# A change to a kernel

A Trainium2 kernel in Tile. Each change is traced through the code before it is run; then its result is given, and at the end why.

## The inputs

From the reference program:

~~~python
D_MODEL = 1024
BATCH = 1
SEQ = 512
DEPTH = 2
N_MIXERS = 2
BLOCK_Q = 128
EPS = 1e-6
FOX_HEADS = 16
FOX_HEAD_DIM = D_MODEL // FOX_HEADS
FOX_IN = 3 * D_MODEL + FOX_HEADS
FORGET_BIAS_INIT = 3.0
MLA_HEADS = 16
MLA_Q_RANK = 384
MLA_KV_RANK = 256
MLA_NOPE_DIM = 64
MLA_ROPE_DIM = 32
MLA_V_DIM = 64
MLA_QK_DIM = MLA_NOPE_DIM + MLA_ROPE_DIM
MLA_IN = MLA_Q_RANK + MLA_KV_RANK + MLA_ROPE_DIM
ROPE_THETA = 10000.0
N_GROUPS = 4
EXPERTS_PER_GROUP = 4
N_EXPERTS = N_GROUPS * EXPERTS_PER_GROUP
TOP_K_IN_GROUP = 2
D_EXPERT = 256
N_FOX_LAYERS = (DEPTH + 1) // 2
N_MLA_LAYERS = DEPTH // 2
DEPTH_2 = 1
CHUNK = 64
MIX_WIDTH = D_MODEL
CONV_WIDTH = MIX_WIDTH // 2
CONV_KSIZE = 31
RW_WIDTH = MIX_WIDTH - CONV_WIDTH
RW_HEAD_DIM = 64
RW_HEADS = RW_WIDTH // RW_HEAD_DIM
LORA_W = 64
LORA_A = 64
LORA_G = 128
RW_PROJ = 3 * RW_WIDTH + LORA_W + LORA_A + LORA_G
IN_PROJ = 2 * CONV_WIDTH + RW_PROJ
PEER_HEADS = 8
PEER_NKEYS = 128
PEER_TOPK = 16
PEER_QDIM = 256
LN_EPS = 1e-5
def setup_inputs(seed=0):
    out = dict(first_inputs(seed))
    for name, value in second_inputs(seed + 1).items():
        if name != "x":
            out[name + "_2"] = value
    return out
def setup_inputs(seed=0):
    import zlib
    import numpy as np
    out = dict(_drawn_inputs(seed))
    spreads = {}
    factors = {'b_ada': 3.082,
     'mix_norm': 7.409,
     'ffn_norm': 3.352,
     'fox_q_norm': 7.809,
     'fox_k_norm': 8.0,
     'mla_q_lat_norm': 8.0,
     'mla_kv_lat_norm': 8.0,
     'mla_q_norm': 8.0,
     'mla_k_norm': 8.0,
     'moe_b_grp': 8.0,
     'moe_b_rt': 8.0,
     'cond_b_2': 5.15,
     'conv_b_2': 8.0,
     'conv_ln_g_2': 55.103,
     'conv_ln_b_2': 200.0,
     'rw_w2_2': 38.852,
     'rw_a0_2': 8.0,
     'rw_kk_2': 61.047,
     'rw_ka_2': 35.507,
     'rw_rk_2': 4.498,
     'rw_lnx_g_2': 64.0,
     'rw_lnx_b_2': 200.0,
     'ln1_b_2': 2.804,
     'ln2_b_2': 2.781}
    for name, (base, spread) in spreads.items():
        noise = np.random.default_rng([zlib.crc32(name.encode()), seed]).standard_normal(out[name].shape)
        drawn = base * np.exp(spread * noise) if base else spread * noise
        out[name] = __import__('jax').numpy.asarray(drawn.astype(out[name].dtype))
    for name, factor in factors.items():
        out[name] = (out[name] * factor).astype(out[name].dtype)
    return out
~~~

## The kernel

This version passes the check below. Parts that the changes do not touch are left out, as marked.

~~~python
import contextlib
import functools
import concourse.bass as bass
import concourse.tile as tile
from concourse import mybir
from concourse.masks import make_identity
F32 = mybir.dt.float32
F32R = mybir.dt.float32r
BF16 = mybir.dt.bfloat16
I32 = mybir.dt.int32
U32 = mybir.dt.uint32
AF = mybir.ActivationFunctionType
OP = mybir.AluOpType
AX = mybir.AxisListType
PSUM = bass.MemoryType.PSUM
NEG = -1.0e30
CAP = 104
T = 512
D = 1024
class Net:
# ... lines 21 to 27 stand in the diff
        self.wp = ec(tc.tile_pool(name="wstream", bufs=1))
        self.xp = ec(tc.tile_pool(name="resid", bufs=1))
        self.sm = ec(tc.tile_pool(name="small", bufs=2))
        self.dram = ec(tc.tile_pool(name="dram", bufs=1, space=bass.MemoryType.DRAM))
        self.ps_acc = ec(tc.tile_pool(name="ps_acc", bufs=1, space=PSUM))
        self.ps = None
        self.consts()
    def psum(self, tag, bufs, shape=(128, 512), name=None):
        pool = self.ps_acc if tag == "acc" else self.ps
        return pool.tile(list(shape), F32, tag=tag, bufs=bufs, name=name or tag)
    def psum_pool(self, name):
        return self.tc.tile_pool(name=name, bufs=1, space=PSUM, reuse_waits="tile")
    def consts(self):
        nc, cp = self.nc, self.cp
        self.ident = cp.tile([128, 128], F32, name="ident")
        make_identity(nc, self.ident)
        self.ident_b = cp.tile([128, 128], BF16, name="ident_b")
        nc.vector.tensor_copy(self.ident_b, self.ident)
# ... lines 46 to 53 left out
        self.before = cp.tile([128, 128], BF16, name="before")
        nc.gpsimd.affine_select(self.before, self.ones_b, pattern=[[1, 128]], base=0, channel_multiplier=-1,
                                compare_op=OP.is_gt, fill=0.0)
# ... lines 57 to 62 left out
        self.tok = cp.tile([128, 2, 4, 2], F32, name="tok")
        for k in range(2):
            for j, base in enumerate((0, k * T - (1 << 20))):
                nc.gpsimd.iota(self.tok[:, k, :, j], pattern=[[128, 4]], base=base, channel_multiplier=1,
# ... lines 67 to 71 left out
    def wtile(self, tag, dt):
        k = self.turn[tag] = self.turn.get(tag, 0) + 1
        n = self.extra.get(tag, 0) if self.more else 0
        if n and k % (n + 4) >= 4:
            return self.more.tile([128, 1024], dt, tag=tag + "x", bufs=n, name=tag)
        return self.wp.tile([128, 1024], dt, tag=tag, bufs=4, name=tag)
    def raw(self, src):
        w = src.shape[-1]
        r = self.wtile("wraw", F32)
        self.nc.sync.dma_start(out=r[:, :w], in_=src)
        return r
    def weight(self, src, w=1024, eng=None):
        nc = self.nc
        eng = eng or nc.vector
        r = self.raw(src)
# ... lines 87 to 89 left out
        with self.tc.issue_after(hold) if hold else contextlib.nullcontext():
            nc.scalar.activation(hi[:, :w], r[:, :w], AF.Copy)
        self.low = eng.tensor_tensor(lo[:, :w], r[:, :w], hi[:, :w].bitcast(F32), op=OP.subtract).ins
        return hi, lo
    def mm3(self, out, l, r, start, stop):
        mm = self.nc.tensor.matmul
        mm(out=out, lhsT=l[0], rhs=r[0], start=start, stop=False)
        mm(out=out, lhsT=l[0], rhs=r[1], start=False, stop=False)
        mm(out=out, lhsT=l[1], rhs=r[0], start=False, stop=stop)
    def small(self, shape, name, dt=F32, bufs=2):
        return self.sm.tile(list(shape), dt, tag=name, bufs=bufs, name=name)
    def rsqrt(self, x, n, name, bufs=2):
        nc = self.nc
        p = x.shape[0]
# ... lines 104 to 106 left out
        V = nc.vector
        V.tensor_scalar(t, x.bitcast(I32), 1, None, op0=OP.arith_shift_right)
        V.tensor_scalar(y.bitcast(I32), t, -1, 0x5F3759DF, op0=OP.mult, op1=OP.add)
        for _ in range(3):
# ... lines 111 to 128 left out
        ps = self.psum("misc", 1)
# ... lines 130 to 138 left out
        row = self.wp.tile([128, 1024], F32, tag="wraw", bufs=4, name="ada_row")[:, :512]
        nc.scalar.activation(row, ps, AF.Copy)
        pt = self.psum("tr", 2)
# ... lines 142 to 148 left out
    def step(self, n):
        for _ in range(n):
            next(self.aside)
# ... lines 152 to 156 left out
    def col_sum(self, x, n, pool, square, acc=None):
        nc = self.nc
        V = nc.vector
# ... lines 160 to 162 left out
        st = self.psum("misc", 1)
# ... lines 164 to 166 left out
    def chunk_sum(self, x, n, pool, square):
        nc = self.nc
        V = nc.vector
        w = x.shape[-1]
        acc = pool.tile([128, w], F32, tag="n_acc", bufs=2, name="n_acc")
# ... lines 172 to 177 left out
        else:
            for c in range(n):
# ... lines 180 to 185 left out
                last = acc if c else t
# ... lines 187 to 196 left out
    def rms(self, x, pool, acc=None):
        k = x.shape[-1] // 128
        st = self.col_sum(x, 8, pool, True, acc)
# ... lines 200 to 202 left out
    def modulate(self, x, r, a, sh, h, pool):
        nc = self.nc
        n = x.shape[-1]
        rb = self.psum("acc", 2)
# ... lines 207 to 216 left out
        self.nc.vector.scalar_tensor_tensor(a, sc, 1.0, gain, op0=OP.add, op1=OP.mult)
        return a
    def rms_mod(self, x, gain, sc, sh, hp, pool, tiles=((0, 512),)):
# ... lines 220 to 226 left out
    def head(self, prep, o, pt, pool):
        nc = self.nc
        score, vh, vl = prep()
        yield
        pth, ptl = pt
        ps = {}
# ... lines 233 to 244 left out
        def turn(i):
# ... lines 246 to 273 left out
    def heads(self, quart, oT, pool):
        nc = self.nc
        ready, run, pt = [], [], []
        for k in range(1):
            pt.append([pool.tile([128, 13, 128], F32R, name=f"pt{k}{n}") for n in "hl"])
# ... lines 279 to 285 left out
        more = fill()
        while not ready:
            next(more)
        for head in range(16):
            r0 = (head % 2) * 64
            run.append(self.head(ready.pop(0), oT[r0:r0 + 64, head // 2, :], pt[head % len(pt)], pool))
            last = head == 15
# ... lines 293 to 301 left out
    def fox_cum(self, h, keep, pool):
        nc, A = self.nc, self.A
# ... lines 304 to 314 left out
        xf = pool.tile([16, 512], F32, name="f_x")
# ... lines 316 to 319 left out
        nc.scalar.activation(ex, ab, AF.Exp, scale=-1.0)
# ... lines 321 to 323 left out
        nc.vector.scalar_tensor_tensor(lf, xf, 0.0, ln, op0=OP.min, op1=OP.subtract)
        pt = self.psum("tr", 2)
# ... lines 326 to 341 left out
        for r in range(3):
# ... lines 343 to 349 left out
            if r < 2:
                nxt = pool.tile([16, 512], F32, tag="f_r", bufs=2, name="f_r")
# ... lines 352 to 354 left out
    def fox_heads(self, h, cum, oT, pool):
        nc, A = self.nc, self.A
# ... lines 357 to 361 left out
        def quart(quart, ready):
# ... lines 363 to 383 left out
            vh = pool.tile([128, 4, 256], F32R, tag="v_h", bufs=2, name="v_h")
# ... lines 385 to 393 left out
        def prep(quart, hh, qk, vh, vl):
            st = []
# ... lines 396 to 429 left out
        per = 1024 // n
# ... lines 431 to 458 left out
        nc, A = self.nc, self.A
        V = nc.vector
# ... lines 461 to 491 left out
        eng.tensor_tensor(t[0], x1, c, op=OP.mult)
        eng.tensor_tensor(t[1], x2, s, op=OP.mult)
        eng.tensor_tensor(t[2], x1, s, op=OP.mult)
        eng.tensor_tensor(t[3], x2, c, op=OP.mult)
        eng.tensor_tensor(x1, t[0], t[1], op=OP.subtract)
        eng.tensor_tensor(x2, t[2], t[3], op=OP.add)
    def mla(self, h, cs, pool, pre):
        nc, A = self.nc, self.A
        V = nc.vector
# ... lines 501 to 545 left out
        nc, A = self.nc, self.A
        V = nc.vector
# ... lines 548 to 614 left out
        V = self.nc.vector
        m = pool.tile([128, n], F32, name=name + "_m")
        V.tensor_reduce(m, x, axis=AX.X, op=OP.max)
# ... lines 618 to 621 left out
        V.tensor_reduce(f, e, axis=AX.X, op=OP.max)
# ... lines 623 to 625 left out
        nc, A = self.nc, self.A
# ... lines 627 to 633 left out
        V = nc.vector
        wr, br = loads
        keep = self.keep = stack.enter_context(self.pool("e_l", "right"))
# ... lines 637 to 639 left out
        acc = keep.tile([128, 512], F32, name="e_acc")
        pl = self.psum("S", 2)
        pt = self.psum("S", 2)
# ... lines 643 to 664 left out
    def moe_route(self, r, keep, pool):
        nc, A = self.nc, self.A
        V = nc.vector
        _, _, pt, br = self.begun
# ... lines 669 to 674 left out
        ge = pool.tile([128, 4, 4], F32, name="ge")
# ... lines 676 to 678 left out
        V.tensor_reduce(gs, ge, axis=AX.X, op=OP.add)
# ... lines 680 to 685 left out
        V.scalar_tensor_tensor(ig, o1, NEG, ig, op0=OP.mult, op1=OP.add)
        m2, o2 = self.first_max(ig, 4, 4, pool, "e2")
        dm = pool.tile([128, 4], F32, name="dm")
        V.tensor_tensor(dm, m2, m1, op=OP.subtract)
        nc.scalar.activation(dm, dm, AF.Exp)
        den = pool.tile([128, 4], F32, name="den")
        V.scalar_tensor_tensor(den, dm, 1.0, gs, op0=OP.add, op1=OP.mult)
# ... lines 693 to 720 left out
        V.tensor_reduce(pos, mf, axis=AX.X, op=OP.add)
# ... lines 722 to 728 left out
        V = nc.vector
        io = pool.tile([128, CAP], F32, tag="l_io", name=f"io{b}")
        nc.gpsimd.iota(io, pattern=[[1, CAP]], base=CAP * b, channel_multiplier=0, allow_small_or_imprecise_dtypes=True)
        at = pool.tile([128, 8, CAP], F32, tag="l_at", name=f"at{b}")
        V.tensor_tensor(at, io[:, None, :].to_broadcast([128, 8, CAP]), pos[:, :, None].to_broadcast([128, 8, CAP]),
                        op=OP.is_equal)
        ps = self.psum("pv", 1)
# ... lines 736 to 745 left out
    def moe_rows(self, hf, pool, dram, name):
        nc = self.nc
        rows = dram.tile([T, D], F32, name=name)
# ... lines 749 to 760 left out
    def moe_block(self, l, e, lists, rows, y, pool, first=False):
        nc, A = self.nc, self.A
        tok, row, wt = lists[0][:, 0, e:e + 1], lists[0][:, 1, e:e + 1], lists[1][:, e:e + 1]
        V = nc.vector
# ... lines 765 to 779 left out
        pa = self.psum("acc", 2)[:CAP]
# ... lines 781 to 788 left out
        sg = pool.tile([CAP, 256], F32, tag="sg", bufs=2, name="sg")
        nc.scalar.activation(sg, pa[:, :256], AF.Silu)
        hd = pool.tile([CAP, 256], F32, tag="hd", bufs=2, name="hd")
        V.scalar_tensor_tensor(hd, sg, wt, pa[:, 256:], op0=OP.mult, op1=OP.mult)
        yield
        pt = self.psum("tr", 2)
# ... lines 795 to 801 left out
        py = [self.psum("S", 2)[:CAP] for _ in range(2)]
# ... lines 803 to 829 left out
    def moe_layer(self, l, x, gain, mod):
        nc = self.nc
        V = nc.vector
        dram = self.dram
        keep = self.keep
        self.extra = dict(wraw=12, whi=3, wlo=3)
        with self.pool("e_w", "right") as self.more:
            for t in ("wraw", "whi", "wlo"):
                self.turn[t] = 3
            with self.pool("e_h") as p:
                acc, a, _, _ = self.begun
# ... lines 841 to 848 left out
                rows = self.moe_rows(h, p, dram, f"rows{l}")
# ... lines 850 to 872 left out
    def pool(self, name, side=None):
        return self.tc.tile_pool(name=name, bufs=1, reuse_waits="tile", **({"side": side} if side else {}))
# ... lines 875 to 899 left out
    def center(self, x, n, out, pool, eps, t0=0, w=T):
        nc = self.nc
        V = nc.vector
# ... lines 903 to 905 left out
        st = self.col_sum(x[:, 0:n, e], n, pool, False)
# ... lines 907 to 915 left out
        st = self.col_sum(out[:, 0:n, e], n, pool, True)
# ... lines 917 to 919 left out
        rb = self.psum("misc", 1)
        self.bcast_cols(rb, r, k)
        return rb[:, :w]
    def adaln(self, x, sc, sh, xc, h, pool, tiles=((0, 512),)):
        nc = self.nc
        a = self.small([128, 8], "n_a")
        nc.vector.tensor_scalar(a, sc, 1.0, None, op0=OP.add)
        hi, lo = h
        for t0, w in tiles:
            e = slice(t0, t0 + w)
            rb = self.center(x, 8, xc, pool, 1e-5, t0, w)
            for c in range(8):
                nc.vector.scalar_tensor_tensor(xc[:, c, e], xc[:, c, e], a[:, c:c + 1], rb, op0=OP.mult, op1=OP.mult)
                self.spread(xc[:, c, e], sh[:, c:c + 1], hi[:, c, e], lo[:, c, e], c)
    def post_ln(self, x, g, b, pool):
        nc = self.nc
        rb = self.center(x, 8, x, pool, 1e-5)
        for c in range(8):
            nc.vector.scalar_tensor_tensor(x[:, c, :], x[:, c, :], g[:, c:c + 1], rb, op0=OP.mult, op1=OP.mult)
            nc.scalar.activation(x[:, c, :], x[:, c, :], AF.Identity, bias=b[:, c:c + 1])
    def proj_feat(self, src, h, n=T, eng=None):
        w = self.weight(src, eng=eng)
        ps = self.psum("acc", 2)
        for kd in range(8):
            e = slice(kd * 128, (kd + 1) * 128)
            self.mm3(ps[:, :n], (w[0][:, e], w[1][:, e]), (h[0][:, kd, :n], h[1][:, kd, :n]), kd == 0, kd == 7)
        return ps[:, :n]
    def load_cols(self, pool, name):
        a = self.A[name]
        t = pool.tile(list(a.shape), F32, name=name)
        self.nc.scalar.dma_start(out=t, in_=a)
        return t
    def shift_mix(self, ps, mu, om, out):
        nc = self.nc
        nc.scalar.activation(out, ps, AF.Copy, scale=om)
        nc.vector.scalar_tensor_tensor(out[:, 1:], ps[:, :511], mu, out[:, 1:], op0=OP.mult, op1=OP.add)
    def head_rows(self, v, pool):
        nc = self.nc
        pt = self.psum("tr", 2)
        for i in range(4):
            nc.tensor.transpose(pt[:2, i * 128:(i + 1) * 128], v[:, 2 * i:2 * i + 2], self.ident)
        r = pool.tile([2, 512], F32, tag="hrow", bufs=2, name="hrow")
        nc.scalar.activation(r, pt[:2, :], AF.Copy)
        ps = self.psum("misc", 1)
        nc.tensor.matmul(out=ps, lhsT=self.sel2, rhs=r, start=True, stop=True)
        return ps
    def head_sums(self, sq, st):
        for i in range(4):
            self.nc.tensor.matmul(out=st[:, 2 * i:2 * i + 2], lhsT=sq[:, i * 128:(i + 1) * 128], rhs=self.half,
                                  start=True, stop=True)
    def second_consts(self, pool):
# ... lines 971 to 986 left out
        nc.vector.scalar_tensor_tensor(self.cent, self.block1, -1.0 / 64, self.ident, op0=OP.mult, op1=OP.add)
        self.incl = pool.tile([128, 128], F32, name="incl")
        nc.vector.memset(self.incl, 0.0)
        for j in range(4):
            nc.vector.memset(self.incl[32 * j:32 * j + 32, 32 * j:32 * j + 32], 1.0)
        nc.vector.tensor_tensor(self.incl, self.incl, self.tri, op=OP.mult)
        self.mask3 = pool.tile([128, 384], F32, name="mask3")
        self.strict = self.mask3[:, 128:256]
# ... lines 995 to 1026 stand in the diff
        om = pool.tile([128, 14], F32, name="one_mu")
        V.tensor_scalar(om, mu, -1.0, 1.0, op0=OP.mult, op1=OP.add)
        w0 = pool.tile([128, 512], F32, name="rw_w0")
        nc.scalar.dma_start(out=w0, in_=A["rw_w0"].to_broadcast([128, 512]))
        wa = pool.tile([128, 512], F32, name="rw_wa")
        nc.scalar.dma_start(out=wa, in_=A["rw_wa2"])
        a0 = self.load_cols(pool, "rw_a0")
        pkk = self.load_cols(pool, "rw_kk")
        pka = self.load_cols(pool, "rw_ka")
        prk = self.load_cols(pool, "rw_rk")
# ... lines 1037 to 1039 left out
        self.shift_mix(self.proj_feat(A["w_in2"][20], h), mu[:, 12:13], om[:, 12:13], lora)
        nc.scalar.activation(lora[:64, :], lora[:64, :], AF.Tanh)
        sgd = fin.tile([128, 512], F32, name="sgd")
        self.shift_mix(self.proj_feat(A["w_in2"][21], h), mu[:, 13:14], om[:, 13:14], sgd)
        nc.scalar.activation(sgd, sgd, AF.Sigmoid)
        wc = keep.tile([128, 4, 16], F32, name="wc_end")
        ar = keep.tile([128, 4, 4, 2, 128], F32, name="ar")
        be = keep.tile([128, 4, 512], F32, name="be")
        ka = keep.tile([128, 4, 512], F32, name="ka")
        vt = keep.tile([128, 4, 512], F32, name="v_tok")
        bv = fin.tile([128, 4, 512], F32, name="bv")
        cdec = 0.6065306597126334
        by32 = lambda x: x.rearrange("p (g a b) -> p g a b", g=4, b=32)
# ... lines 1053 to 1059 stand in the diff
                nc.tensor.matmul(out=ps[:, i * 128:(i + 1) * 128], lhsT=lora[:64, i * 128:(i + 1) * 128], rhs=wa[:64, ce],
                                 start=True, stop=True)
            V.tensor_tensor(sg.rearrange("p (a b) -> p a b", a=4), ps.rearrange("p (a b) -> p a b", a=4),
                            w0[:, None, ce].to_broadcast([128, 4, 128]), op=OP.add)
            nc.scalar.activation(sg, sg, AF.Sigmoid)
            at = tmp("a")
            ps = self.psum("acc", 2)
            nc.tensor.matmul(out=ps, lhsT=wa[64:, ce], rhs=lora[64:, :], start=True, stop=True)
            nc.scalar.activation(at, ps, AF.Sigmoid, bias=a0[:, c:c + 1])
            iw = tmp("iw")
            ps = self.psum("acc", 2)
            for i in range(4):
                nc.tensor.matmul(out=ps[:, i * 128:(i + 1) * 128], lhsT=sg[:, i * 128:(i + 1) * 128], rhs=self.incl,
# ... lines 1073 to 1075 left out
            nc.scalar.activation(ew[:, :, 1:33], ps.rearrange("p (a b) -> p a b", b=32), AF.Exp, scale=-cdec)
            nc.scalar.activation(iw, ps, AF.Exp, scale=cdec)
            V.tensor_copy(wc[:, c, :], ew[:, :, 32])
            k = tmp("k")
            kk = tmp("kk")
            self.shift_mix(self.proj_feat(A["w_in2"][12 + c], h), mu[:, 4 + c:5 + c], om[:, 4 + c:5 + c], k)
            V.tensor_scalar(kk, k, pkk[:, c:c + 1], None, op0=OP.mult)
            sq = tmp("r")
            nc.scalar.activation(sq, kk, AF.Square)
            st = self.psum("pv", 1)
            self.head_sums(sq, st)
            v8 = self.small([128, 8], "kk_v")
            V.tensor_scalar(v8, st[:, :8], 1e-24, None, op0=OP.max)
            row = self.head_rows(self.rsqrt(v8, 8, "kk_r"), pool)
            V.tensor_tensor(kk, kk, row, op=OP.mult)
            V.tensor_tensor(ar[:, c, :, 0, :].rearrange("p g (a b) -> p g a b", b=32), by32(kk),
                            ew[:, :, 0:32].rearrange("p (g a) b -> p g a b", g=4), op=OP.mult)
            V.tensor_tensor(be[:, c, :], kk, at, op=OP.mult)
            V.tensor_tensor(be[:, c, :], be[:, c, :], iw, op=OP.mult)
            V.tensor_scalar(at, at, pka[:, c:c + 1], oka[:, c:c + 1], op0=OP.mult, op1=OP.add)
            V.tensor_tensor(k, k, at, op=OP.mult)
            V.tensor_tensor(ka[:, c, :], k, iw, op=OP.mult)
            r = tmp("r")
            self.shift_mix(self.proj_feat(A["w_in2"][8 + c], h), mu[:, c:c + 1], om[:, c:c + 1], r)
            V.tensor_tensor(ar[:, c, :, 1, :].rearrange("p g (a b) -> p g a b", b=32), by32(r),
                            ew[:, :, 1:33].rearrange("p (g a) b -> p g a b", g=4), op=OP.mult)
            v = tmp("v")
            self.shift_mix(self.proj_feat(A["w_in2"][16 + c], h), mu[:, 8 + c:9 + c], om[:, 8 + c:9 + c], v)
            V.scalar_tensor_tensor(r, r, prk[:, c:c + 1], k, op0=OP.mult, op1=OP.mult)
            pb = self.psum("misc", 1)
            nc.tensor.matmul(out=pb, lhsT=self.block1, rhs=r, start=True, stop=True)
            V.tensor_tensor(bv[:, c, :], pb, v, op=OP.mult)
            self.to_tok(v, vt, c)
        return dict(wc=wc, ar=ar, be=be, ka=ka, sgd=sgd), vt, bv
    def to_tok(self, src, dst, c):
        nc = self.nc
        pt = self.psum("tr", 2)
# ... lines 1113 to 1122 stand in the diff
            for g in range(4):
                nc.tensor.matmul(out=ps[:, g * 128:(g + 1) * 128], lhsT=s["be"][r0:r0 + 64, c, g * 128:(g + 1) * 128],
# ... lines 1125 to 1132 stand in the diff
            e = slice(32 * cl, 32 * cl + 32)
            nc.sync.dma_start(out=ad[cl].rearrange("q s t -> s q t"),
                              in_=am[e, :, :, 32 * cl:32 * cl + 32].rearrange("s h g t -> s (h g) t"))
        nc.sync.dma_start(out=a.rearrange("q s t -> q (s t)"), in_=ad.rearrange("c q s t -> (c q) (s t)"))
# ... lines 1137 to 1241 stand in the diff
        lg = self.load_cols(pool, "rw_lnx_g")
        lb = self.load_cols(pool, "rw_lnx_b")
        g2 = self.load_cols(pool, "rw_g2")
        for c in range(4):
            ps = self.psum("acc", 2)
            nc.tensor.matmul(out=ps, lhsT=self.cent, rhs=yr[:, c, :], start=True, stop=True)
            nc.scalar.activation(yr[:, c, :], ps, AF.Copy)
            sq = pool.tile([128, 512], F32, tag="ro_sq", bufs=2, name="ro_sq")
            nc.scalar.activation(sq, ps, AF.Square)
            st = self.psum("pv", 1)
            self.head_sums(sq, st)
            v = self.small([128, 8], "ro_v")
            V.tensor_scalar(v, st[:, :8], 1.0 / 64, 64e-5, op0=OP.mult, op1=OP.add)
            row = self.head_rows(self.rsqrt(v, 8, "ro_r"), pool)
            V.scalar_tensor_tensor(yr[:, c, :], yr[:, c, :], lg[:, c:c + 1], row, op0=OP.mult, op1=OP.mult)
            V.scalar_tensor_tensor(yr[:, c, :], yr[:, c, :], lb[:, c:c + 1], bv[:, c, :], op0=OP.add, op1=OP.add)
            pg = self.psum("acc", 2)
            nc.tensor.matmul(out=pg, lhsT=g2[:, c * 128:(c + 1) * 128], rhs=s_sgd, start=True, stop=True)
            V.tensor_tensor(yr[:, c, :], pg, yr[:, c, :], op=OP.mult)
    def second_mix(self, x, mod):
        nc = self.nc
        V = nc.vector
        with self.pool("s_y") as py:
            y = py.tile([128, 8, 512], F32, name="s_y")
# ... lines 1266 to 1296 stand in the diff
            b = self.load_cols(p, "ln1_b")
            self.post_ln(x, g, b, p)
    def top16(self, x, w, v, i, pool):
        V = self.nc.vector
        V.max(out=v[:, 0:8], in_=x)
        V.max_index(out=i[:, 0:8], in_max=v[:, 0:8], in_values=x)
        y = pool.tile([128, w], F32, tag=f"t16_{w}", bufs=2, name="t16")
        V.match_replace(out=y, in_to_replace=v[:, 0:8], in_values=x, imm_value=-3.0e38)
        V.max(out=v[:, 8:16], in_=y)
        V.max_index(out=i[:, 8:16], in_max=v[:, 8:16], in_values=y)
    CAND = ((0, 1, 16, 0), (1, 1, 8, 16), (2, 1, 5, 24), (3, 1, 4, 29), (4, 1, 3, 33), (5, 3, 2, 36), (8, 8, 1, 42))
    def peer_top(self, h, v1, i1, cv, ci, pool):
        nc, A = self.nc, self.A
        V = nc.vector
        for m in range(16):
            hd, half = m // 2, m % 2
            ps = self.proj_feat(A["peer_wq"][m], h, eng=nc.gpsimd)
            q = pool.tile([128, 512], F32, tag="pq", bufs=2, name="pq")
            nc.scalar.activation(q, ps, AF.Copy)
            kt = pool.tile([128, 128], F32, tag="pk", bufs=2, name="pk")
            nc.sync.dma_start(out=kt, in_=A["peer_k"][m])
            pt = self.psum("S", 2)
            for i in range(4):
                e = slice(i * 128, (i + 1) * 128)
                nc.tensor.matmul(out=pt[:, e], lhsT=q[:, e], rhs=kt, start=True, stop=True)
            sc = pool.tile([128, 512], F32, tag="psc", bufs=2, name="psc")
            nc.scalar.activation(sc, pt, AF.Copy)
            for i in range(4):
                self.top16(sc[:, i * 128:(i + 1) * 128], 128, v1[:, i, hd, half, :], i1[:, i, hd, half, :], pool)
            if half:
                cand = pool.tile([128, 4, 50], F32, tag="cand", bufs=2, name="cand")
                for r0, n, w, at in self.CAND:
                    nc.gpsimd.tensor_tensor(cand[:, :, at:at + n * w].rearrange("p i (a b) -> p i a b", b=w),
                                            v1[:, :, hd, 0, r0:r0 + n, None].to_broadcast([128, 4, n, w]),
                                            v1[:, :, hd, 1, None, 0:w].to_broadcast([128, 4, n, w]), op=OP.add)
                for i in range(4):
                    self.top16(cand[:, i, :], 50, cv[:, i, hd, :], ci[:, i, hd, :], pool)
    def peer_pick(self, h, keep, pool):
        nc = self.nc
        V = nc.vector
        v1 = pool.tile([128, 4, 8, 2, 16], F32, name="v1")
        i1 = pool.tile([128, 4, 8, 2, 16], U32, name="i1")
        sc = pool.tile([128, 4, 8, 16], F32, name="psel")
        ci = pool.tile([128, 4, 8, 16], U32, name="pci")
        self.peer_top(h, v1, i1, sc, ci, pool)
        g = sc.rearrange("p a b k -> p (a b) k")
# ... lines 1343 to 1346 left out
        V.tensor_reduce(mx, g, axis=AX.X, op=OP.add)
# ... lines 1348 to 1352 left out
        step = pool.tile([128, 16], F32, name="step")
        nc.gpsimd.memset(step, 0.0)
        for r0, n, w, at in self.CAND:
            for r in range(r0, r0 + n):
                nc.gpsimd.memset(first[:, r:r + 1], float(at + (r - r0) * w))
                if r < 15:
                    nc.gpsimd.memset(step[:, r + 1:r + 2], float(w))
        gate = sc.rearrange("p a b k -> p a (b k)")
# ... lines 1361 to 1363 left out
        for i in (3, 0, 1, 2):
            new = lambda name, shape, dt=F32, bufs=2: pool.tile([128] + shape, dt, tag=name, bufs=bufs, name=name)
# ... lines 1366 to 1370 left out
            V.scalar_tensor_tensor(jump, jump, 64.0, step[:, None, :].to_broadcast([128, 8, 16]), op0=OP.mult, op1=OP.add)
# ... lines 1372 to 1374 left out
            ge = new("pge", [8, 16, 16], BF16)
# ... lines 1376 to 1407 left out
    def peer_gates(self, trip, gd, pool):
        nc = self.nc
        V = nc.vector
        io = pool.tile([128, 128], F32, name="io")
        nc.gpsimd.iota(io, pattern=[[1, 128]], base=0, channel_multiplier=0, allow_small_or_imprecise_dtypes=True)
        tr = trip.rearrange("p a b c -> p a (b c)")
        for blk in range(12):
            st = pool.tile([128, 128, 32], F32, tag="stage", bufs=2, name="stage")
            for oc in range(4):
                t0 = blk * 32 + oc * 8
                a1 = pool.tile([128, 8, 128], F32, tag="a1", bufs=2, name="a1")
                for t in range(8):
# ... lines 1420 to 1424 left out
                    else:
                        eng = V if t < 3 else nc.gpsimd
# ... lines 1427 to 1439 left out
    def peer_layer(self, x, mod):
        nc, A = self.nc, self.A
        V = nc.vector
        NZ, ND = 20, 16
# ... lines 1444 to 1446 left out
        with self.pool("p_keep") as keep:
# ... lines 1448 to 1452 left out
            xf = x.rearrange("p a b -> p (a b)")
# ... lines 1454 to 1473 left out
            with self.pool("p_run") as p, self.psum_pool("ps_y") as py:
# ... lines 1475 to 1484 left out
                        z8[b] = p.tile([128, 8], F32, tag="pz", bufs=3, name="pz")
# ... lines 1486 to 1495 left out
                def fetch(a):
# ... lines 1497 to 1506 left out
                    turn = nc.gpsimd.tensor_tensor(hid.rearrange("p (b t) -> p b t", t=32),
# ... lines 1508 to 1526 left out
                nxt = fetch(0)
                for a in range(128):
                    hh, hl, w, low = nxt
                    if a < 127:
                        nxt = fetch(a + 1)
# ... lines 1532 to 1547 left out
        V = nc.vector
# ... lines 1549 to 1571 left out
    def peer_out(self, y, y3, grow, xr, pool):
        nc, A = self.nc, self.A
        V = nc.vector
# ... lines 1575 to 1578 left out
        for tiles in ((3,), (0, 1, 2)):
# ... lines 1580 to 1582 left out
            rows = []
# ... lines 1584 to 1606 left out
        nc, A = self.nc, self.A
# ... lines 1608 to 1726 left out
~~~

## The check

Each version is built for the chip and then run in the instruction-level simulator with its race detector on. The run must end, and the outputs must be finite and agree with the reference within bounds. A version can fail by a data race, a semaphore race, a deadlock, NaN or inf, wrong values, a read of memory that it has not written, or a refusal by the build. The simulator fills memory that was never written with NaN and refuses most reads of bytes that still belong to an earlier tile. Tile gives a tile its slot at its first write; tiles of one tag take their slots in the order in which the code first writes them, while other ready work may be reordered; a deadlock over slots is found when the kernel is built. The race detector takes semaphore waits and drains, with what follows from them, as order. Queue order serves between TensorE's matmuls and transposes, except in the row-tile case below; on another engine it does not order a compute instruction's write after an earlier compute instruction's read, whatever the distance. It also counts as data races, when nothing orders them, two engines on one PSUM bank and 32-partition quadrant, reads included; two matmuls from different row tiles of one tiling mode into one bank and quadrant; and two Pool instructions in which different Q7 cores both read or both write the same 16 partitions, the cores being counted from each operand's start partition. A wait on an engine's compute instruction covers its earlier compute instructions. Most reads of SBUF or PSUM bytes last written under another tensor's name are refused, padding included.

## Change 1, to the kernel above

~~~diff
--- before.py
+++ after.py
@@ -21,7 +21,7 @@
     def __init__(self, nc, tc, ctx, A, out, dbg=None):
         self.nc, self.tc, self.ctx, self.A, self.out = nc, tc, ctx, A, out
         self.dbg = dbg or {}
-        self.more, self.extra, self.turn = None, {}, {}
+        self.more, self.extra, self.turn, self.ND = None, {}, {}, 10
         self.holds, self.hold = [], None
         ec = ctx.enter_context
         self.cp = ec(tc.tile_pool(name="const", bufs=1))
@@ -995,32 +995,50 @@
         nc.vector.tensor_tensor(self.strict, self.incl, self.ident, op=OP.subtract)
         nc.vector.tensor_copy(self.mask3[:, 0:128], self.incl)
         nc.vector.tensor_copy(self.mask3[:, 256:384], self.incl)
-    def conv(self, h, y, pool):
-        nc = self.nc
-        V = nc.vector
-        cw = self.load_cols(pool, "conv_w")
-        cb = self.load_cols(pool, "conv_b")
+    def conv_in(self, h, room, sg):
+        nc = self.nc
+        self.u = []
+        for c in range(4):
+            u = room[:, c * 542:(c + 1) * 542]
+            nc.gpsimd.memset(u[:, :30], 0.0)
+            pb = self.proj_feat(self.A["w_in2"][4 + c], h, eng=nc.gpsimd)
+            nc.scalar.activation(sg, pb, AF.Sigmoid)
+            pa = self.proj_feat(self.A["w_in2"][c], h, eng=nc.gpsimd)
+            nc.vector.tensor_tensor(u[:, 30:], pa, sg, op=OP.mult)
+            self.u.append(u)
+            yield
+    def conv_taps(self, acc, room, after):
+        nc = self.nc
+        V = nc.vector
+        cw, cb = self.conv_w
+        ND = self.ND
+        for c in range(4):
+            u = self.u[c]
+            tap = lambda j: (u[:, j:j + 512], cw[:, c, j:j + 1])
+            sums = room[:, 2168:2680]
+            with self.tc.issue_after(after):
+                V.tensor_scalar(acc[:, c, :], tap(0)[0], tap(0)[1], cb[:, c:c + 1], op0=OP.mult, op1=OP.add)
+            nc.scalar.activation(sums, tap(30)[0], AF.Copy, scale=tap(30)[1])
+            for j in range(ND, 30):
+                t = room[:, 2680 + j % 2 * 512:3192 + j % 2 * 512]
+                nc.scalar.activation(t, tap(j)[0], AF.Copy, scale=tap(j)[1])
+                nc.gpsimd.tensor_tensor(sums, sums, t, op=OP.add)
+                k = j - ND + 1
+                if k < ND:
+                    V.scalar_tensor_tensor(acc[:, c, :], *tap(k), acc[:, c, :], op0=OP.mult, op1=OP.add)
+                yield
+            V.tensor_tensor(acc[:, c, :], acc[:, c, :], sums, op=OP.add)
+            yield
+    def conv_end(self, y, pool):
+        nc = self.nc
         g = self.load_cols(pool, "conv_ln_g")
         b = self.load_cols(pool, "conv_ln_b")
         acc = y[:, 0:4]
-        for c in range(4):
-            self.step(4)
-            u = pool.tile([128, 542], F32, tag="cv_u", bufs=2, name="cv_u")
-            nc.gpsimd.memset(u[:, :30], 0.0)
-            pb = self.proj_feat(self.A["w_in2"][4 + c], h)
-            sg = pool.tile([128, 512], F32, tag="cv_sg", bufs=2, name="cv_sg")
-            nc.scalar.activation(sg, pb, AF.Sigmoid)
-            pa = self.proj_feat(self.A["w_in2"][c], h)
-            V.tensor_tensor(u[:, 30:], pa, sg, op=OP.mult)
-            V.tensor_scalar(acc[:, c, :], u[:, 0:512], cw[:, c, 0:1], cb[:, c:c + 1], op0=OP.mult, op1=OP.add)
-            for j in range(1, 31):
-                V.scalar_tensor_tensor(acc[:, c, :], u[:, j:j + 512], cw[:, c, j:j + 1], acc[:, c, :], op0=OP.mult,
-                                       op1=OP.add)
         rb = self.center(acc, 4, acc, pool, 1e-5)
         for c in range(4):
-            V.scalar_tensor_tensor(acc[:, c, :], acc[:, c, :], g[:, c:c + 1], rb, op0=OP.mult, op1=OP.mult)
+            nc.vector.scalar_tensor_tensor(acc[:, c, :], acc[:, c, :], g[:, c:c + 1], rb, op0=OP.mult, op1=OP.mult)
             nc.scalar.activation(y[:, c, :], acc[:, c, :], AF.Silu, bias=b[:, c:c + 1])
-    def rwkv_in(self, h, keep, fin, pool):
+    def rwkv_in(self, h, keep, fin, room, pool):
         nc, A = self.nc, self.A
         V = nc.vector
         mu = self.load_cols(pool, "mu_shift")
@@ -1053,7 +1071,7 @@
         for c in range(4):
             self.step(4)
             ce = slice(c * 128, (c + 1) * 128)
-            tmp = lambda name, bufs=1: pool.tile([128, 512], F32, tag="i_" + name, bufs=bufs, name=name)
+            tmp = lambda name: room[:, ("sg", "a", "iw", "k", "kk", "r", "v").index(name), :]
             sg = tmp("sg")
             ps = self.psum("acc", 2)
             for i in range(4):
@@ -1113,10 +1131,9 @@
         for i in range(4):
             nc.tensor.transpose(pt[:, i * 128:(i + 1) * 128], src[:, i * 128:(i + 1) * 128], self.ident)
         nc.scalar.activation(dst[:, :, c * 128:(c + 1) * 128], pt.rearrange("p (a b) -> p a b", a=4), AF.Copy)
-    def rwkv_solve(self, s, xbd, pool):
-        nc = self.nc
-        V = nc.vector
-        am = pool.tile([128, 8, 4, 128], F32, name="am")
+    def rwkv_solve(self, s, am, room):
+        nc = self.nc
+        V = nc.vector
         for hd in range(8):
             r0, c = (hd % 2) * 64, hd // 2
             ps = self.psum("S", 2)
@@ -1125,8 +1142,7 @@
                                  rhs=s["ar"][r0:r0 + 64, c, g, 0, :], start=True, stop=True)
             V.tensor_tensor(am[:, hd], ps.rearrange("p (a b) -> p a b", a=4),
                             self.strict[:, None, :].to_broadcast([128, 4, 128]), op=OP.mult)
-        a = pool.tile([128, 32, 32], F32, name="sys_a")
-        x = pool.tile([128, 32, 32], F32, name="sys_x")
+        a, x, tmp = [room[:, k:k + 2, :].rearrange("p a (b c) -> p (a b) c", c=32) for k in (0, 2, 4)]
         ad = self.dram.tile([4, 32, 32, 32], F32, name="sys_ad")
         xd = self.dram.tile([4, 32, 32, 32], F32, name="sys_xd")
         for cl in range(4):
@@ -1137,105 +1153,116 @@
         V.memset(x, 0.0)
         for t in range(32):
             V.memset(x[:, t, t:t + 1], 1.0)
-        tmp = pool.tile([128, 32, 32], F32, name="sys_t")
         for t in range(1, 32):
             V.tensor_tensor(tmp[:, :t, :t], x[:, :t, :t], a[:, :t, t].rearrange("p (o u) -> p o u", o=1).to_broadcast([128, t, t]),
                             op=OP.mult)
-            V.tensor_reduce(x[:, :t, t], tmp[:, :t, :t], axis=AX.X, op=OP.add, negate=True)
+            last = V.tensor_reduce(x[:, :t, t], tmp[:, :t, :t], axis=AX.X, op=OP.add, negate=True).ins
         nc.sync.dma_start(out=xd.rearrange("c q s t -> (c q) (s t)"), in_=x.rearrange("q s t -> q (s t)"))
         for cl in range(4):
             e = slice(32 * cl, 32 * cl + 32)
-            nc.sync.dma_start(out=xbd[e, :, :, 32 * cl:32 * cl + 32].rearrange("s h g t -> s (h g) t"),
+            nc.sync.dma_start(out=am[e, :, :, 32 * cl:32 * cl + 32].rearrange("s h g t -> s (h g) t"),
                               in_=xd[cl].rearrange("q s t -> s q t"))
-    def rwkv_scan(self, s, xbd, vt, y, pool):
+        return last
+    def rwkv_terms(self, s, xbd, vt, g, pool):
         nc = self.nc
         V = nc.vector
         mm = nc.tensor.matmul
         wc = s["wc"]
+        ge = slice(g * 128, (g + 1) * 128)
+        big = lambda name, shape, bufs=2: pool.tile([128] + shape, F32, tag=name, bufs=bufs, name=name)
+        q1, q2 = big("q1", [4, 128]), big("q2", [4, 128])
+        mt, u = [self.wp.tile([128, 1024], F32, tag="wraw", bufs=4, name=n).rearrange("p (c n k) -> p c n k", c=4, n=4)
+                 for n in ("mt", "u")]
+        yield q1, q2, mt, u
+        for c in range(4):
+            pt = self.psum("tr", 2)
+            for k, src in enumerate((s["be"], s["ka"])):
+                t = big("wc", [128])
+                V.tensor_tensor(t.rearrange("p (a b) -> p a b", b=32), src[:, c, ge].rearrange("p (a b) -> p a b", b=32),
+                                wc[:, c, 4 * g:4 * g + 4, None].to_broadcast([128, 4, 32]), op=OP.mult)
+                nc.tensor.transpose(pt[:, k * 128:(k + 1) * 128], t, self.ident)
+            bk = big("bk", [4, 256])
+            for cl in range(4):
+                m = self.incl[:, 32 * cl + 31:32 * cl + 32]
+                if cl % 2:
+                    nc.scalar.activation(bk[:, cl, :], pt[:, :256], AF.Copy, scale=m)
+                else:
+                    V.tensor_scalar(bk[:, cl, :], pt[:, :256], m, None, op0=OP.mult)
+            rhs = big("rhs", [2, 128])
+            pt = self.psum("tr", 2)
+            nc.tensor.transpose(pt[:, :128], s["ar"][:, c, g, 0, :], self.ident)
+            nc.scalar.activation(rhs[:, :, 0:64], pt[:, :128].rearrange("p (a b) -> p a b", a=2), AF.Copy)
+            pm = self.psum("pv", 1)
+            pq = self.psum("acc", 2)
+            for j in range(2):
+                hd = 2 * c + j
+                r0 = 64 * j
+                he = slice(hd * 64, (hd + 1) * 64)
+                vh = vt[:, g, he]
+                sc = self.psum("S", 2)
+                mm(out=sc[:, 0:128], lhsT=s["be"][r0:r0 + 64, c, ge], rhs=s["ar"][r0:r0 + 64, c, g, 1, :],
+                   start=True, stop=True)
+                mm(out=sc[:, 128:384], lhsT=s["ka"][r0:r0 + 64, c, ge],
+                   rhs=s["ar"][r0:r0 + 64, c, g, :, :].rearrange("p a b -> p (a b)"), start=True, stop=True)
+                sb = big("sb", [3, 128], 3)
+                V.tensor_tensor(sb.rearrange("p a b -> p (a b)"), sc[:, 0:384], self.mask3, op=OP.mult)
+                pz = self.psum("tr", 2)
+                mm(out=pz[:, 0:64], lhsT=sb[:, 1, :], rhs=vh, start=True, stop=True)
+                nc.scalar.activation(rhs[:, j, 64:128], pz[:, 0:64], AF.Copy)
+                mm(out=pz[:, 128:256], lhsT=xbd[:, hd, g, :], rhs=rhs[:, j, :], start=True, stop=True)
+                p = big("p12", [128], 3)
+                nc.scalar.activation(p, pz[:, 128:256], AF.Copy, scale=-1.0)
+                mm(out=pq[r0:r0 + 64, 0:128], lhsT=p[:, 0:64], rhs=sb[:, 0, :], start=True, stop=True)
+                mm(out=pq[r0:r0 + 64, 128:256], lhsT=p[:, 64:128], rhs=sb[:, 0, :], start=True, stop=False)
+                mm(out=pq[r0:r0 + 64, 128:256], lhsT=vh, rhs=sb[:, 2, :], start=False, stop=True)
+                bt, kt = bk[:, :, r0:r0 + 64], bk[:, :, 128 + r0:192 + r0]
+                mm(out=pm[r0:r0 + 64, 0:256], lhsT=p[:, 0:64], rhs=bt, start=True, stop=True)
+                for cl in range(4):
+                    o = pm[r0:r0 + 64, 256 + cl * 64:320 + cl * 64]
+                    mm(out=o, lhsT=bt[:, cl, :], rhs=p[:, 64:128], start=True, stop=False)
+                    mm(out=o, lhsT=kt[:, cl, :], rhs=vh, start=False, stop=True)
+            V.tensor_tensor(q1[:, c, :], pq[:, 0:128], s["ar"][:, c, g, 1, :], op=OP.add)
+            nc.scalar.activation(q2[:, c, :], pq[:, 128:256], AF.Copy)
+            nc.scalar.activation(u[:, c], pm[:, 256:512].rearrange("p (a b) -> p a b", a=4), AF.Copy)
+            for cl in range(4):
+                V.scalar_tensor_tensor(mt[:, c, cl, :], self.id2, wc[:, c, 4 * g + cl:4 * g + cl + 1],
+                                       pm[:, cl * 64:(cl + 1) * 64], op0=OP.mult, op1=OP.add)
+            yield
+    def rwkv_scan(self, s, xbd, vt, y, pool):
+        nc = self.nc
+        V = nc.vector
+        mm = nc.tensor.matmul
         st = pool.tile([128, 4, 64], F32, tag="state", bufs=3, name="state")
         V.memset(st, 0.0)
+        rows = lambda hd: (slice((hd % 2) * 64, (hd % 2) * 64 + 64), hd // 2)
+        gen = self.rwkv_terms(s, xbd, vt, 0, pool)
+        nxt = next(gen)
+        for _ in gen:
+            yield
         for g in range(4):
-            ge = slice(g * 128, (g + 1) * 128)
-            big = lambda name, n=512, bufs=2: pool.tile([128, n], F32, tag=name, bufs=bufs, name=name)
-            tok = []
-            for name, src in (("b_tok", s["be"]), ("k_tok", s["ka"])):
-                t = big("wc", bufs=1)
-                V.tensor_tensor(t.rearrange("p (c a b) -> p c a b", c=4, b=32),
-                                src[:, :, ge].rearrange("p c (a b) -> p c a b", b=32),
-                                wc[:, :, 4 * g:4 * g + 4, None].to_broadcast([128, 4, 4, 32]), op=OP.mult)
-                pt = self.psum("tr", 2)
-                for c in range(4):
-                    nc.tensor.transpose(pt[:, c * 128:(c + 1) * 128], t[:, c * 128:(c + 1) * 128], self.ident)
-                d = pool.tile([128, 4, 512], F32, tag=name, bufs=1, name=name)
-                for cl in range(4):
-                    m = self.incl[:, 32 * cl + 31:32 * cl + 32]
-                    if cl % 2:
-                        nc.scalar.activation(d[:, cl, :], pt, AF.Copy, scale=m)
-                    else:
-                        V.tensor_scalar(d[:, cl, :], pt, m, None, op0=OP.mult)
-                tok.append(d)
-            bt, kt = tok
-            q1 = big("q1").rearrange("p (c t) -> p c t", c=4)
-            q2 = big("q2").rearrange("p (c t) -> p c t", c=4)
-            mt = big("mt", 1024).rearrange("p (c n k) -> p c n k", c=4, n=4)
-            p2 = big("p2", bufs=1).rearrange("p (h v) -> p h v", h=8)
-            for c in range(4):
-                rhs = pool.tile([128, 2, 128], F32, tag="rhs", bufs=2, name="rhs")
-                pt = self.psum("tr", 2)
-                nc.tensor.transpose(pt[:, :128], s["ar"][:, c, g, 0, :], self.ident)
-                nc.scalar.activation(rhs[:, :, 0:64], pt[:, :128].rearrange("p (a b) -> p a b", a=2), AF.Copy)
-                pm = self.psum("pv", 1)
-                pq = self.psum("acc", 2)
-                for j in range(2):
-                    hd = 2 * c + j
-                    r0 = 64 * j
-                    vh = vt[:, g, hd * 64:(hd + 1) * 64]
-                    sc = self.psum("S", 2)
-                    mm(out=sc[:, 0:128], lhsT=s["be"][r0:r0 + 64, c, ge], rhs=s["ar"][r0:r0 + 64, c, g, 1, :],
-                       start=True, stop=True)
-                    mm(out=sc[:, 128:384], lhsT=s["ka"][r0:r0 + 64, c, ge],
-                       rhs=s["ar"][r0:r0 + 64, c, g, :, :].rearrange("p a b -> p (a b)"), start=True, stop=True)
-                    sb = pool.tile([128, 3, 128], F32, tag="sb", bufs=2, name="sb")
-                    V.tensor_tensor(sb.rearrange("p a b -> p (a b)"), sc[:, 0:384], self.mask3, op=OP.mult)
-                    pz = self.psum("tr", 2)
-                    mm(out=pz[:, 0:64], lhsT=sb[:, 1, :], rhs=vh, start=True, stop=True)
-                    nc.scalar.activation(rhs[:, j, 64:128], pz[:, 0:64], AF.Copy)
-                    mm(out=pz[:, 128:256], lhsT=xbd[:, hd, g, :], rhs=rhs[:, j, :], start=True, stop=True)
-                    p = pool.tile([128, 128], F32, tag="p12", bufs=2, name="p12")
-                    nc.scalar.activation(p, pz[:, 128:256], AF.Copy, scale=-1.0)
-                    nc.gpsimd.tensor_copy(p2[:, hd, :], p[:, 64:128])
-                    mm(out=pq[r0:r0 + 64, 0:128], lhsT=p[:, 0:64], rhs=sb[:, 0, :], start=True, stop=True)
-                    mm(out=pq[r0:r0 + 64, 128:256], lhsT=p[:, 64:128], rhs=sb[:, 0, :], start=True, stop=False)
-                    mm(out=pq[r0:r0 + 64, 128:256], lhsT=vh, rhs=sb[:, 2, :], start=False, stop=True)
-                    mm(out=pm[r0:r0 + 64, 0:256], lhsT=p[:, 0:64], rhs=bt[:, :, hd * 64:(hd + 1) * 64], start=True,
-                       stop=True)
-                V.tensor_tensor(q1[:, c, :], pq[:, 0:128], s["ar"][:, c, g, 1, :], op=OP.add)
-                nc.scalar.activation(q2[:, c, :], pq[:, 128:256], AF.Copy)
-                for cl in range(4):
-                    V.scalar_tensor_tensor(mt[:, c, cl, :], self.id2, wc[:, c, 4 * g + cl:4 * g + cl + 1],
-                                           pm[:, cl * 64:(cl + 1) * 64], op0=OP.mult, op1=OP.add)
+            q1, q2, mt, u = nxt
+            if g < 3:
+                gen = self.rwkv_terms(s, xbd, vt, g + 1, pool)
+                nxt = next(gen)
             for cl in range(4):
                 n = 4 * g + cl
                 e = slice(32 * cl, 32 * cl + 32)
-                py = self.psum("acc", 2)
+                ps = self.psum("misc", 1)
+                if n < 15:
+                    for hd in range(8):
+                        r, c = rows(hd)
+                        mm(out=ps[r, 128 + c * 64:192 + c * 64], lhsT=mt[r, c, cl, :], rhs=st[r, c, :], start=True, stop=True)
                 for hd in range(8):
-                    r0, c = (hd % 2) * 64, hd // 2
-                    mm(out=py[r0:r0 + 64, c * 32:(c + 1) * 32], lhsT=st[r0:r0 + 64, c, :], rhs=q1[r0:r0 + 64, c, e],
-                       start=True, stop=True)
-                V.tensor_tensor(y[:, :, 32 * n:32 * n + 32], py[:, :128].rearrange("p (a b) -> p a b", a=4), q2[:, :, e],
+                    r, c = rows(hd)
+                    mm(out=ps[r, c * 32:(c + 1) * 32], lhsT=st[r, c, :], rhs=q1[r, c, e], start=True, stop=True)
+                if n < 15:
+                    st = pool.tile([128, 4, 64], F32, tag="state", bufs=3, name="state")
+                    V.tensor_tensor(st, ps[:, 128:384].rearrange("p (a b) -> p a b", a=4), u[:, :, cl, :], op=OP.add)
+                V.tensor_tensor(y[:, :, 32 * n:32 * n + 32], ps[:, :128].rearrange("p (a b) -> p a b", a=4), q2[:, :, e],
                                 op=OP.add)
-                if n == 15:
-                    break
-                ps = self.psum("S", 2)
-                for hd in range(8):
-                    r0, c = (hd % 2) * 64, hd // 2
-                    o = ps[r0:r0 + 64, c * 64:(c + 1) * 64]
-                    he = slice(hd * 64, (hd + 1) * 64)
-                    mm(out=o, lhsT=bt[:, cl, he], rhs=p2[:, hd, :], start=True, stop=False)
-                    mm(out=o, lhsT=kt[:, cl, he], rhs=vt[:, g, he], start=False, stop=False)
-                    mm(out=o, lhsT=mt[r0:r0 + 64, c, cl, :], rhs=st[r0:r0 + 64, c, :], start=False, stop=True)
-                st = pool.tile([128, 4, 64], F32, tag="state", bufs=3, name="state")
-                V.tensor_copy(st, ps[:, :256].rearrange("p (a b) -> p a b", a=4))
+                if g < 3:
+                    next(gen, None)
+                yield
     def rwkv_out(self, yr, s_sgd, bv, pool):
         nc = self.nc
         V = nc.vector
@@ -1266,31 +1293,39 @@
             self.id2 = py.tile([128, 64], F32, name="id2")
             V.tensor_tensor(self.id2, self.ident[:, 0:64], self.ident[:, 64:128], op=OP.add)
             self.second_consts(py)
+            yr = y[:, 4:8]
+            xf = x.rearrange("p a b -> p (a b)")
+            xd = self.dram.tile([128, 8, 512], F32, name="s_xd")
+            nc.sync.dma_start(out=xd, in_=x)
             with self.pool("s_fin") as fin:
-                with self.pool("s_keep") as keep:
+                self.conv_w = self.load_cols(fin, "conv_w"), self.load_cols(fin, "conv_b")
+                with self.pool("s_keep") as keep, self.pool("s_mix", "right") as px:
                     with self.pool("s_h") as ph:
                         with self.pool("s_pre") as pre:
                             h = [ph.tile([128, 8, 512], F32R, name=n) for n in ("h_hi", "h_lo")]
                             self.adaln(x, mod[:, 8:16], mod[:, 0:8], y, h, pre, tiles=[(128 * i, 128) for i in range(4)])
-                        with self.pool("s_conv") as p:
-                            self.conv(h, y, p)
                         with self.pool("s_in") as p:
-                            s, vt, bv = self.rwkv_in(h, keep, fin, p)
-                    with self.pool("s_mix") as px:
+                            s, vt, bv = self.rwkv_in(h, keep, fin, y, p)
                         xbd = px.tile([128, 8, 4, 128], F32, name="xbd")
-                        nc.gpsimd.memset(xbd, 0.0)
-                        with self.pool("s_solve") as p:
-                            self.rwkv_solve(s, xbd, p)
-                        yr = y[:, 4:8]
-                        with self.pool("s_scan") as p:
-                            self.rwkv_scan(s, xbd, vt, yr, p)
+                        solved = self.rwkv_solve(s, xbd, y)
+                        for _ in self.conv_in(h, xf, y[:, 6, :]):
+                            self.step(4)
+                    taps = self.conv_taps(y, xf, solved)
+                    with self.pool("s_scan") as p:
+                        for _ in self.rwkv_scan(s, xbd, vt, yr, p):
+                            for _ in range(4):
+                                next(taps, None)
+                        for _ in taps:
+                            pass
+                nc.sync.dma_start(out=x, in_=xd)
                 with self.pool("s_out") as p:
+                    self.conv_end(y, p)
                     self.rwkv_out(yr, s["sgd"], bv, p)
             if "yd" in self.dbg:
                 nc.sync.dma_start(out=self.dbg["yd"], in_=y)
             with self.pool("s_proj") as p:
                 for c in range(8):
-                    V.tensor_scalar(x[:, c, :], x[:, c, :], 2.0 ** 0.25, None, op0=OP.mult)
+                    nc.scalar.activation(x[:, c, :], x[:, c, :], AF.Copy, scale=2.0 ** 0.25)
                 self.out_proj(x, y, self.A["w_out2"], mod[:, 16:24], p)
         with self.pool("s_ln") as p:
             g = self.load_cols(p, "ln1_g")
~~~

### Trace

1. The diff, hunk by hunk.
- `__init__`: adds `self.ND = 10`.
- `conv` becomes `conv_in`, `conv_taps` and `conv_end`. `u`, `sums` and `t` are slices of `xf`, `sg` is `y[:, 6, :]`, and the taps are split over DVE, ScalarE and GpSimd.
- `rwkv_in`: the temporaries are `y[:, 0..6, :]`.
- `rwkv_solve`: `am` is `xbd`; `a`, `x`, `tmp` are slices of `y`; the `xbd` memset goes.
- `rwkv_terms` is new: `mt` and `u` take tag `wraw` (4 slots), and `pm` ("pv") gets new accumulation groups.
- `rwkv_scan`: state and output matmuls share one `ps` ("misc", 1 buffer).
- `second_mix`: `x` is saved to `s_xd` and restored, the pools are renested, and the final scale moves to ScalarE.

2. Is `x` safe as scratch? `dma_start(out=xd, in_=x)` and `adaln` read it before `conv_in` writes `xf`, and Tile tracks accesses to one tile. `xf` has 4096 columns. `u` covers 0:2168 (4 × 542), `sums` 2168:2680, and `t` 2680:3192 or 3192:3704. The ranges are disjoint and in bounds. Each `u` is written whole: `memset(u[:, :30])` and `u[:, 30:]` (512 columns). `dma_start(out=x, in_=xd)` follows the drained `taps` and precedes the scale.

3. Is every tap counted once? DVE does tap 0 with the bias. ScalarE starts `sums` with tap 30. The loop `j` = 10..29 adds 20 taps to `sums`. `k = j - 9` gives 1 at j=10, 9 at j=18, and 10 at j=19, where `k < ND` fails, so DVE does taps 1..9. The total is 1 + 9 + 20 + 1 = 31. `acc` is `y`, written at `y[:, 0:4]`, while the scan writes `y[:, 4:8]`. All GpSimd operands are SBUF from partition 0. `issue_after(after)` names an instruction already traced, so it adds no cycle.

4. Do the `rwkv_in` temporaries clash? The old tags had `bufs=1`, so each name already had one slot. `sq = tmp("r")` is consumed by `head_sums` before `r = tmp("r")` is written. `adaln` uses `y` as `xc` only until `h` is made. The line defining `ew` is left out. Each printed temporary is written before it is read.

5. Does `xbd` stay block-diagonal without the memset? `am[:, hd]` is written for all 8 heads as `ps * self.strict`. `strict` is `incl - ident`, and `incl` is zero outside the 32×32 diagonal blocks, so off-diagonal entries are a finite product with 0. The first DMAs read the diagonal blocks, and the last DMAs overwrite them after the solve. `a`, `x`, `tmp` are `y[:, 0:2]`, `y[:, 2:4]`, `y[:, 4:6]`, each 1024 columns = 32 × 32, and `sg` at `y[:, 6]` lies clear of them. The zeros needed by `lhsT=xbd[:, hd, g, :]` are present.

6. Do the new groups in `pm` lose bits? For j=0, `pm[0:64, 0:256]` is a closed start/stop matmul. Then cl=0 writes 256:320 with `start=True` followed at once by `start=False`, and cl=3 writes 448:512. Each start clears bits, not data, and no other start falls between a pair. j=1 uses quadrants 2 and 3. All these have K=128 operands from partition 0. `bt[:, cl, :]` is `bk[:, cl, r0:r0+64]`, the transpose of chunk c, equal to the old `bt[:, cl, he]`. `u + mt·st` reproduces the old three-term sum.

7. Do the `wraw` slots suffice? g=0 takes two slots, first written at its c=0. Terms for g=1 take the other two during scan g=0. Terms for g=2 are traced at cl=0 of scan g=1, after every reader of g=0's tiles. The same holds for g=3, and `q1`, `q2` with two buffers follow that pattern. The generator behind `self.step(4)` also uses `wraw` (`ada_row`); its lines are left out. The number of steps stays 16 + 16, all before the scan. The printed lines form no slot cycle.

8. Does the generator cover all four chunks? `next(gen)` returns at the first `yield`. Four `next(gen, None)` calls at cl=0..3 run c=0..3. For g=0, `for _ in gen` drains it. All of `mt` and `u` is traced before the scan of that g reads them.

9. The scan's row tiles. `rows(hd)` gives partitions 0:64 for even heads and 64:128 for odd ones. The operands `mt[r, c, cl, :]`, `st[r, c, :]`, `q1[r, c, e]` start at partition 0 or 64 with K=64, so consecutive matmuls come from different row tiles into one bank. Do they share a quadrant? The output is `ps[r, ...]`, so row tile 0 writes quadrants 0 and 1 and row tile 64 writes quadrants 2 and 3. The check counts bank and quadrant together, and these differ. State columns run 128:192 (c=0) to 320:384 (c=3), output columns 0:32 to 96:128. All are closed start/stop matmuls.

10. Other writers of "misc". The single slot is reused each n, and the next tile's matmuls wait for the release by the two DVE reads. Both reads are on DVE with one PSUM input each. At n=15 the state part is skipped and `ps[:, 128:384]` is not read. `st` is rebound only after the output matmuls have been traced with the old state.

11. Tag "S" in the terms. `sc` for j=0 comes from row tile 0 and for j=1 from row tile 64, both over 128 output partitions. Each j takes its own tile, and two live tiles hold different banks. With the scan's "S" use gone, the slots alternate j=0, j=1, and any reuse waits on the DVE read of the earlier tile.

12. Two engines on one bank. `bk` is filled from `pt[:, :256]` by ScalarE and DVE in turn, and `pm` is now read by ScalarE (`u[:, c]`) and DVE (`mt`). The Trainium skill's page "PSUM — Partial Sum Buffer" warns that two readers on one bank and quadrant collide even at disjoint columns. Each pair lies within one tile, and Tile serializes same-bank accesses by two engines within a tensor. That ordering covers `pm`, `pq` and `pt`.

13. SBUF space. `s_mix` is now open while `s_h` is live. During the solve `xbd` (16 KiB) sits beside `h` (32 KiB), with keep about 56 KiB and fin about 10.5 KiB. In exchange the seven 2 KiB temporaries, the conv pool and the 28 KiB solve pool are gone. The scan pool shrinks: `q1`, `q2` 8 KiB, `bk` 8 KiB, `sb` 4.5 KiB, and the rest about 7.5 KiB. The peak with `h` was `s_in` at 14 KiB plus constants, against 16 KiB plus those constants now. The sizes of `const`, `wstream` and `small` are left out, so the total cannot be formed.

14. Remaining operands. `eng=nc.gpsimd` subtracts SBUF tiles `r` and `hi` only. `conv_w` and `conv_b` are loaded in `fin`, which outlives the taps. `activation(x, x, AF.Copy, scale=...)` is an in-place SBUF operation with an immediate. `conv_end` centres `y[:, 0:4]` after the last tap.

15. Weighing. No printed line gives a race, an unwritten read or a wrong sum. The open items are the SBUF peak and the hidden `wraw` user. The riskiest new access is the pair of row tiles writing one "misc" bank, closed by `out=ps[r, ...]`, which keeps them in different quadrants. The version is expected to pass.

Verdict before the run: it passes the check (chance of passing: 70 in 100).

### Result

The version passed the check.

## Why change 1 passed

A near version failed with a data race:

~~~text
PsumBankConflict: PSUM bank conflict (core 0): PE WRITE(pv_28652) and the earlier PE WRITE(pv_28652) both use PSUM bank 7, partitions 0-31, and nothing orders them: the earlier instruction is PE instruction #6551 and engine PE is only synchronized with PE instructions through #6544. PSUM collision: two Tensor Engine matmuls from different row tiles (stationary operands at SBUF partitions 0 and 32, tiling mode 32x64) write the same PSUM bank quadrant (partitions 0-63 and 0-63) without ordering. The PE array runs different row tiles of one tiling mode concurrently; on trn2 this is NRT error 1004 (PSUM_COLLISION) at 4 or more fp32 columns per matmul and silently wrong sums at 1-2 columns.
[cut]
~~~

From that version to this one (the hunks that bear on the fault; one other is left out):

~~~diff
--- before.py
+++ after.py
@@ -1188,4 +1176,17 @@
         yield q1, q2, mt, u
         for c in range(4):
+            pt = self.psum("tr", 2)
+            for k, src in enumerate((s["be"], s["ka"])):
+                t = big("wc", [128])
+                V.tensor_tensor(t.rearrange("p (a b) -> p a b", b=32), src[:, c, ge].rearrange("p (a b) -> p a b", b=32),
+                                wc[:, c, 4 * g:4 * g + 4, None].to_broadcast([128, 4, 32]), op=OP.mult)
+                nc.tensor.transpose(pt[:, k * 128:(k + 1) * 128], t, self.ident)
+            bk = big("bk", [4, 256])
+            for cl in range(4):
+                m = self.incl[:, 32 * cl + 31:32 * cl + 32]
+                if cl % 2:
+                    nc.scalar.activation(bk[:, cl, :], pt[:, :256], AF.Copy, scale=m)
+                else:
+                    V.tensor_scalar(bk[:, cl, :], pt[:, :256], m, None, op0=OP.mult)
             rhs = big("rhs", [2, 128])
             pt = self.psum("tr", 2)
@@ -1215,11 +1216,10 @@
                 mm(out=pq[r0:r0 + 64, 128:256], lhsT=p[:, 64:128], rhs=sb[:, 0, :], start=True, stop=False)
                 mm(out=pq[r0:r0 + 64, 128:256], lhsT=vh, rhs=sb[:, 2, :], start=False, stop=True)
+                bt, kt = bk[:, :, r0:r0 + 64], bk[:, :, 128 + r0:192 + r0]
+                mm(out=pm[r0:r0 + 64, 0:256], lhsT=p[:, 0:64], rhs=bt, start=True, stop=True)
                 for cl in range(4):
-                    k = slice(32 * cl, 32 * cl + 32)
-                    o = pm[r0:r0 + 64, cl * 64:(cl + 1) * 64]
-                    mm(out=o, lhsT=p[k, 0:64], rhs=bt[k, he], start=True, stop=True)
                     o = pm[r0:r0 + 64, 256 + cl * 64:320 + cl * 64]
-                    mm(out=o, lhsT=bt[k, he], rhs=p[k, 64:128], start=True, stop=False)
-                    mm(out=o, lhsT=kt[k, he], rhs=vt[k, g, he], start=False, stop=True)
+                    mm(out=o, lhsT=bt[:, cl, :], rhs=p[:, 64:128], start=True, stop=False)
+                    mm(out=o, lhsT=kt[:, cl, :], rhs=vh, start=False, stop=True)
             V.tensor_tensor(q1[:, c, :], pq[:, 0:128], s["ar"][:, c, g, 1, :], op=OP.add)
             nc.scalar.activation(q2[:, c, :], pq[:, 128:256], AF.Copy)
~~~

The weak spot was the set of per-chunk matmuls into `pm`, a single "pv" tile in one PSUM bank.

The near version picked chunk `cl` by slicing the contraction, `k = slice(32 * cl, 32 * cl + 32)`, as in `lhsT=p[k, 0:64]` and `lhsT=kt[k, he]`. Those operands start at partitions 0, 32, 64 and 96, so they are four row tiles. For one `j` all four write `pm[r0:r0 + 64, ...]`. The message reports stationary operands at partitions 0 and 32, mode 32x64, both on partitions 0-63, which fits `j` = 0. Starts 0 and 32 are `k` for `cl` = 0 and `cl` = 1, so the pair is one matmul of each; the message does not say which of the three per chunk.

The rule comes from the message, and the Trainium skill's page "PSUM — Partial Sum Buffer" agrees: different row tiles of one tiling mode collide on one bank and quadrant. Disjoint columns and queue order do not separate them.

This version picks the chunk by a mask. `bk[:, cl, :]` is scaled by `m = self.incl[:, 32 * cl + 31:32 * cl + 32]`, which is zero outside block `cl`. Then `lhsT=bt[:, cl, :]`, `lhsT=kt[:, cl, :]` and `lhsT=p[:, 0:64]` all contract over 128 partitions from partition 0. That is one row tile, so TensorE queue order suffices. The kernel before the change masked `b_tok` and `k_tok` with the same `m`.

The trace in hindsight. Step 6 decided it: "All these have K=128 operands from partition 0" closes the near version's fault, though the step did not credit the mask `m`. Step 15 ranked the "misc" bank as riskiest instead of `pm`.

Step 13 is false in "keep about 56 KiB". The printed tiles give 40.25 KiB: `ar` 16, `be`, `ka` and `vt` 8 each, `wc` 0.25.

Steps 4, 7 and 13 rested on left-out lines (`ew`, the `wraw` user behind `step`, pool sizes). The pass settles that the space fits and no slot cycle forms. Step 9 holds for the check; two row tiles sharing the "misc" bank on a chip is not run.

To carry over. When a change gathers several matmuls into one PSUM tile, list each stationary operand's start partition and contraction size beside its output partitions. Operands sliced at different 32-partition starts, in one tiling mode, must not write the same bank and quadrant without a wait or an explicit drain, even at disjoint columns.
